# A change to a kernel

A Trainium2 kernel in Tile. Each change is traced through the code before it is run; then its result is given, and at the end why.

## The inputs

From the reference program:

~~~python
D_MODEL = 1024
BATCH = 1
SEQ = 2048
DEPTH = 1
D_MIX = D_MODEL
NORM_EPS = 1e-6
GLA_HEADS = 4
GLA_DK = 64
GLA_DV = 128
GLA_KW = GLA_HEADS * GLA_DK
GLA_VW = GLA_HEADS * GLA_DV
GLA_GATE_RANK = 16
GLA_TAU = 16.0
GLA_CHUNK = 64
RWKV_HEAD = 64
RWKV_W = D_MIX - GLA_VW
RWKV_HEADS = RWKV_W // RWKV_HEAD
RWKV_DECAY_RANK = 64
RWKV_A_RANK = 64
RWKV_GN_EPS = 64e-5
GLA_SPLITS = (GLA_KW, GLA_KW, GLA_VW, GLA_GATE_RANK, GLA_VW)
RWKV_SHIFT_SPLITS = (RWKV_W, RWKV_W, RWKV_W, RWKV_DECAY_RANK, RWKV_A_RANK)
GLA_IN = sum(GLA_SPLITS)
RWKV_SHIFT_W = sum(RWKV_SHIFT_SPLITS)
RWKV_IN = RWKV_SHIFT_W + RWKV_W
IN_WIDTH = GLA_IN + RWKV_IN
GRID_W = 64
CTX_LEN = 256
N_MIXERS = 3
MIX_SHORTCONV = 0
MIX_HYENA = 1
MIX_ATTN = 2
CONV_W = 3
EPS = 1e-6
HY_ORDER = 2
HY_EMB = 33
HY_BANDS = (HY_EMB - 1) // 2
HY_FILTER_HIDDEN = 64
HY_FAST_DECAY = 0.3
HY_SLOW_DECAY = 1.5
HY_TARGET = 1e-2
HEAD_DIM = 128
N_Q_HEADS = D_MODEL // HEAD_DIM
N_KV_HEADS = 2
AXIS_DIM = HEAD_DIM // 2
def setup_inputs(seed=0):
    out = dict(first_inputs(seed))
    for name, value in second_inputs(seed + 1).items():
        if name != "x":
            out[name + "_2"] = value
    return out
def setup_inputs(seed=0):
    import zlib
    import numpy as np
    out = dict(_drawn_inputs(seed))
    spreads = {}
    factors = {'gla_gate_bias': 3.004,
     'rwkv_w_up': 3.572,
     'rwkv_a0': 3.399,
     'rwkv_k_k': 2.676,
     'rwkv_ln_w': 2.889,
     'rwkv_ln_b': 6.505,
     'ada_b_2': 3.568,
     'norm_g_2': 4.091}
    for name, (base, spread) in spreads.items():
        noise = np.random.default_rng([zlib.crc32(name.encode()), seed]).standard_normal(out[name].shape)
        drawn = base * np.exp(spread * noise) if base else spread * noise
        out[name] = jnp.asarray(drawn.astype(out[name].dtype))
    for name, factor in factors.items():
        out[name] = (out[name] * factor).astype(out[name].dtype)
    return out
~~~

## The kernel

This version passes the check below. Parts that the changes do not touch are left out, as marked.

~~~python
import itertools
from contextlib import ExitStack
import concourse.bass as bass
import concourse.tile as tile
from concourse import mybir
from concourse._compat import with_exitstack
F32 = mybir.dt.float32
F32R = mybir.dt.float32r
BF16 = mybir.dt.bfloat16
I32 = mybir.dt.int32
U32 = mybir.dt.uint32
AF = mybir.ActivationFunctionType
OP = mybir.AluOpType
AX = mybir.AxisListType
PSUM = bass.MemoryType.PSUM
DRAM = bass.MemoryType.DRAM
T, D = 2048, 1024
KD = D // 128
NB, TB = 4, 512
NE, CAP = 16, 256
SB, EV, AHEAD = 3, 3, 2
HALF = 21
EPS = 1e-6
fills = itertools.count()
def fill(pool, n):
    name = f"fill{next(fills)}"
    pool.tile([128, n], F32, name=name, tag=name)
def bcast_rows(ap, n):
    return bass.AP(tensor=ap.tensor, offset=ap.offset, ap=[[0, 128], [1, n]])
@with_exitstack
def block_kernel(ctx: ExitStack, tc: tile.TileContext, A: dict, out: bass.AP, dbg=None, upto=99):
    nc = tc.nc
    dbg = dbg or {}
    x = A["x"].rearrange("b t d -> (b t) d")
    out = out.rearrange("b t d -> (b t) d")
    const = ctx.enter_context(tc.tile_pool(name="const", bufs=1))
    dram = ctx.enter_context(tc.tile_pool(name="dram", bufs=1, space=DRAM))
    wp = ctx.enter_context(tc.tile_pool(name="wp", bufs=2))
    ji = const.tile([128, 128], F32)
    nc.gpsimd.iota(ji, pattern=[[1, 128]], base=0, channel_multiplier=-1,
                   allow_small_or_imprecise_dtypes=True)
    ident = const.tile([128, 128], F32)
    nc.vector.tensor_scalar(ident, ji, 0.0, None, op0=OP.is_equal)
    mhalf = const.tile([128, 1], F32)
    nc.vector.memset(mhalf, -0.5)
    def rsqrt(dst, src):
        nc.gpsimd.tensor_tensor(dst, src, mhalf.to_broadcast(list(src.shape)), op=OP.pow)
    def wsplit(src, a, pool=wp, n=512, bufs=3, eng=nc.vector):
        raw = pool.tile([128, a, n // a], F32, name="wraw", tag="wraw", bufs=bufs)
        nc.sync.dma_start(raw, src)
        hi = pool.tile([128, a, n // a], F32R, name="whi", tag="whi", bufs=bufs)
        nc.scalar.activation(hi, raw, AF.Copy)
        lo = pool.tile([128, a, n // a], F32R, name="wlo", tag="wlo", bufs=bufs)
        eng.tensor_tensor(lo, raw, hi, op=OP.subtract)
        return hi, lo
    turns_lo = itertools.cycle((nc.gpsimd, nc.vector))
    def wparts(w, c0, k4):
        return wsplit(w[k4 * 128:k4 * 128 + 512, c0:c0 + 128].rearrange("(k p) c -> p k c", p=128), 4,
                      eng=next(turns_lo))
    def dense(ps, rhs, tick, parts):
        for k4 in range(0, KD, 4):
            hi, lo = parts()
            for k in range(4):
                rh, rl = rhs(k4 + k)
                nc.tensor.matmul(ps, hi[:, k, :], rh, start=(k4 + k == 0), stop=False)
                nc.tensor.matmul(ps, hi[:, k, :], rl, start=False, stop=False)
                nc.tensor.matmul(ps, lo[:, k, :], rh, start=False, stop=(k4 + k == KD - 1))
            tick()
    def row(pool, src, name, **kw):
        t = pool.tile([128, D], F32, name=name, **kw)
        nc.sync.dma_start(t, bcast_rows(src, D))
        return t
    sc = const.tile([128, 8], F32)
    fill(const, 24)
    ones = const.tile([128, 1], F32R)
    nc.scalar.activation(ones, mhalf, AF.Copy, scale=-2.0)
    def modulation(chunks, acc_tile, row_tile, bank):
        for c in chunks:
            acc = acc_tile()
            cols = slice(c * 512, c * 512 + 512)
            for k in range(KD):
                raw = wp.tile([128, 512], F32, name="araw", tag="wraw", bufs=3)
# ... lines 83 to 88 left out
            hi = wp.tile([128, 512], F32R, name="ahi", tag="whi", bufs=3)
            nc.scalar.activation(hi, acc, AF.Copy)
            lo = wp.tile([128, 512], F32R, name="alo", tag="wlo", bufs=3)
# ... lines 92 to 101 left out
    mx = dram.tile([12, 128, T], F32, name="mx")
    wa_d = dram.tile([2, 4, 128, T], F32, name="wa_d")
    gin = dram.tile([8, 128, T], F32, name="gin")
    gcs_d = dram.tile([2, 128, T], F32, name="gcs_d")
    gT = dram.tile([KD, 128, T], F32, name="gT")
    orow = dram.tile([T, D], F32, name="orow")
    mvec = [dram.tile([D], F32, name=f"mvec{i}") for i in range(6)]
    lat_d = dram.tile([T, D], F32, name="lat_d")
    hkeep = {}
    pstk = ctx.enter_context(ExitStack())
    psum = pstk.enter_context(tc.tile_pool(name="psum", bufs=1, space=PSUM))
    def pst(tag, shape, bufs=1):
        return psum.tile(shape, F32, name=tag, tag=tag, bufs=bufs)
    gps = ExitStack()
    with ExitStack() as hps:
        ra = ExitStack()
        cst = ra.enter_context(tc.tile_pool(name="cst", bufs=1))
        rp = ra.enter_context(tc.tile_pool(name="rp", bufs=1))
        hp = hps.enter_context(tc.tile_pool(name="hp", bufs=1, side="right"))
        heads1 = []
        done = [0]
        def norm_rows(src, t0, pool=hp, name="xr"):
            xr = pool.tile([128, D], F32, name=name, bufs=3)
            nc.sync.dma_start(xr, src[t0:t0 + 128])
            sq = hp.tile([128, D], BF16, name="sq", tag="ev", bufs=EV)
            ss = hp.tile([128, 2], F32, name="ss", bufs=2)
            nc.scalar.activation(sq, xr, AF.Square, accum_out=ss[:, 0:1])
            nc.vector.tensor_scalar(ss[:, 0:1], ss[:, 0:1], 1.0 / D, EPS, op0=OP.mult, op1=OP.add)
            rsqrt(ss[:, 1:2], ss[:, 0:1])
            return xr, ss[:, 1:2]
        nw_bc = hp.tile([128, D], F32)
# ... lines 133 to 135 left out
        def over_tokens():
            nw = rp.tile([1, D], F32, name="nw", tag="ar", bufs=3)
            nc.sync.dma_start(nw, A["norm_w"])
            one = rp.tile([1, 128], F32, name="one", tag="Ak", bufs=6)
            nc.vector.memset(one, 1.0)
            for c in range(0, D, 512):
                p = pst("mm", [128, 512], 2)
                nc.tensor.matmul(p, one, nw[:, c:c + 512], start=True, stop=True)
                nc.scalar.activation(nw_bc[:, c:c + 512], p, AF.Copy)
        def fetch(n=3, *where):
            if todo and len(ready) < n:
                xr, rs = norm_rows(x, todo.pop(0), *where)
                if len(todo) >= 4 * (NB - 1):
                    if len(todo) == 4 * NB - 1:
                        over_tokens()
                    nc.vector.scalar_tensor_tensor(xr, xr, rs, nw_bc, op0=OP.mult, op1=OP.mult)
                else:
                    nc.scalar.activation(xr, xr, AF.Copy, scale=rs)
                    nc.gpsimd.tensor_tensor(xr, xr, nw_bc, op=OP.mult)
                ready.append(xr)
# ... lines 156 to 159 left out
        def at(s, rank, step):
            plan.setdefault(s, []).append((rank, step))
        def tick():
            for _, step in sorted(plan.pop(slot[0], ()), key=lambda t: t[0]):
                step()
            slot[0] += 1
            for _ in range(2 if heads1 and done[0] < 4 else 0):
                next(heads1[0])
        def run(stages, s, rank):
            def step():
                d = next(stages, None)
                if d is not None:
                    at(slot[0] + d, rank, step)
                else:
                    chains[0] += rank == 0
            at(s, rank, step)
        hT = [hp.tile([128, KD, TB], F32R, name=f"hT{i}") for i in range(2)]
        for b, p in order:
            if p == "m":
                hkeep[b] = [dram.tile([128, KD, TB], F32, name=f"hk{b}{i}") for i in range(2)]
# ... lines 180 to 197 left out
        for (_, p), (_, after) in zip(order, order[1:] + [(0, "")]):
# ... lines 199 to 207 left out
        def parts():
            while len(wready) < AHEAD:
                piece = next(pieces, None)
                if piece is None:
                    break
                wready.append((piece, wparts(A["w_in"][0], *piece)))
            return wready.pop(0)
# ... lines 215 to 222 left out
        vrow = rp.tile([nv, 128], F32, name="vrow", tag="s", bufs=SB)
# ... lines 224 to 232 left out
        vc = const.tile([128, nv], F32)
        nc.vector.tensor_copy(vc, pv[:, :nv])
        def vcol(nme, i):
            return vc[:, col[nme] + i:col[nme] + i + 1]
        omu = cst.tile([128, 13], F32)
        nc.vector.tensor_scalar(omu, vc[:, :13], -1.0, 1.0, op0=OP.mult, op1=OP.add)
        half = cst.tile([128, 12], F32)
        nc.vector.tensor_scalar(half[:, 0:8], vc[:, 13:21], 0.5, None, op0=OP.mult)
        nc.vector.tensor_scalar(half[:, 8:12], vc[:, 25:29], 0.5, None, op0=OP.mult)
        oka = cst.tile([128, 4], F32)
        nc.vector.tensor_scalar(oka, half[:, 8:12], -1.0, 1.0, op0=OP.mult, op1=OP.add)
        pmod = rp.tile([128, 64], F32, name="pmod", tag="s", bufs=SB)
# ... lines 245 to 247 left out
        amask = cst.tile([128, 128], BF16)
# ... lines 249 to 251 left out
        first = hp.tile([128, 256], BF16)
        nc.vector.memset(first, 1.0)
        nc.vector.memset(first.rearrange("p (c t) -> p c t", t=64)[:, :, 0:1], 0.0)
        def sums(t):
            for o in (0, 256):
                h = t[:, o:o + 256]
                nc.vector.tensor_tensor_scan(h, first, h, 0.0, op0=OP.mult, op1=OP.add)
        hsel = cst.tile([128, 2], F32)
# ... lines 260 to 262 left out
        S = cst.tile([128, 4, 64], F32)
        TX = cst.tile([128, 2, 4, 4, 64], F32)
        LX = cst.tile([128, 1536], F32)
        PR = cst.tile([128, 136], F32)
        WP = cst.tile([128, 2, 4, 64], F32)
        carry = cst.tile([128, 13], F32)
        nc.gpsimd.memset(carry, 0.0)
        Ld = dram.tile([2, 2, 4, 4, 2, 32, 32], F32, name="Ld")
        Xd = dram.tile([2, 2, 2, 4, 4, 2, 32, 32], F32, name="Xd")
# ... lines 272 to 275 left out
        modulate = modulation(range(0, 4), lambda: hp.tile([128, 512], F32, name="acc"), lambda: ev(),
                              lambda: pst("mm", [128, 512], 2))
        def clear():
            nc.vector.memset(S, 0.0)
            nc.gpsimd.memset(TX, 0.0)
        at(6, 0, clear)
        def proj(c0, at=""):
            w = []
            def mine():
                piece, w = parts()
                assert piece[0] == c0
                return w
# ... lines 288 to 313 left out
            return ps
        def pair(c0, after=None):
            ps = [pst(("ss", "pu")[i], [128, TB]) if heads1 else pst("mm", [128, TB], 2) for i in range(2)]
            for k in range(KD):
# ... lines 318 to 334 left out
        raw = rp.tile([128, 512], F32, name="upr", tag="s", bufs=SB)
        nc.scalar.dma_start(raw[0:64], A["rwkv_w_up"][0])
        nc.scalar.dma_start(raw[64:128], A["rwkv_a_up"][0])
        up = [hp.tile([128, 512], F32R, name=f"up{i}") for i in range(2)]
        raw2 = rp.tile([128, 512], F32, name="gur", tag="s", bufs=SB)
# ... lines 340 to 342 left out
        gup = hp.tile([96, 256], F32R, name="gup")
        def prepare():
            nc.scalar.activation(up[0], raw, AF.Copy)
            nc.vector.tensor_sub(up[1], raw, up[0])
            nc.scalar.activation(gup, raw2[0:96, 0:256], AF.Copy)
            nc.vector.tensor_sub(raw2[64:96, 0:256], raw2[64:96, 0:256], gup[64:96])
            nc.scalar.activation(gup[64:96], raw2[64:96, 0:256], AF.Copy)
        at(3, 0, prepare)
        lnw_bc, lnb_bc = (cst.tile([128, 512], F32, name=n) for n in ("lnw", "lnb"))
        def norm_weights():
            nc.sync.dma_start(lnw_bc, bcast_rows(A["rwkv_ln_w"], 512))
            nc.sync.dma_start(lnb_bc, bcast_rows(A["rwkv_ln_b"], 512))
        at(8, 1, norm_weights)
        def ev(n=TB, dt=F32):
            return hp.tile([128, n], dt, name="ev", tag="ev", bufs=EV)
# ... lines 358 to 381 left out
        def decays(b, e):
            nc.scalar.activation(e[0:64], e[0:64], AF.Tanh)
            eh, el = (hp.tile([128, n], F32R, name=f"e{i}")[:, 0:TB] for i, n in enumerate((TB, TB + 120)))
# ... lines 385 to 403 left out
        def others(b, starts, after):
# ... lines 405 to 415 left out
            raw = wp.tile([128, KD, 16], F32, name="gwr", tag="wraw", bufs=3)
            nc.sync.dma_start(raw, A["w_in"][0][:, 1024:1040].rearrange("(k p) c -> p k c", p=128))
            gw = wp.tile([128, KD, 32], F32R, name="gw", tag="whi", bufs=3)
# ... lines 419 to 445 left out
        def gate_sums(b, ps):
            e = hp.tile([96, TB], F32R, name="ev", tag="ev", bufs=EV)
# ... lines 448 to 463 left out
        def start_heads():
            for _ in modulate:
                pass
            ra.close()
            L = dict(shared, gp=gps.enter_context(tc.tile_pool(name="gp", bufs=1, reuse_waits="tile")))
            heads1.append(gla_stages(nc, L))
# ... lines 470 to 491 left out
    op_ = rw.enter_context(tc.tile_pool(name="op", bufs=1, side="right", reuse_waits="tile"))
    wo = []
    for c in range(2):
        for k in range(KD):
            raw = wp.tile([128, 512], F32, name="wraw", tag="wraw", bufs=3)
            nc.sync.dma_start(raw, A["w_out"][0][k * 128:k * 128 + 128, c * 512:c * 512 + 512])
            hi = op_.tile([128, 512], F32R, name=f"wohi{k}{c}")
            nc.scalar.activation(hi, raw, AF.Copy)
            lo = op_.tile([128, 512], F32R, name=f"wolo{k}{c}")
# ... lines 501 to 515 left out
    def bank(tag, shape, bufs):
        return ps2[0].tile(shape, F32, name=tag, tag=tag, bufs=bufs)
# ... lines 518 to 532 left out
    with rw:
        def merged(t0):
            o = op_.tile([128, D], F32, name="o", bufs=2)
            nc.sync.dma_start(o, orow[t0:t0 + 128])
            gt = op_.tile([128, KD, 128], F32, name="gt", bufs=2)
            nc.sync.dma_start(gt, gT[:, :, t0:t0 + 128].rearrange("k p t -> p k t"))
            mT = [op_.tile([128, KD, 128], F32R, name=f"mT{i}", bufs=2) for i in range(2)]
# ... lines 540 to 548 left out
        def heads(n):
            next(gla, None)
            while done[0] < n:
                next(gla)
# ... lines 553 to 555 left out
        for t0 in range(0, T, 128):
            if t0 == T // 2:
# ... lines 558 to 560 left out
                ps2.append(ctx.enter_context(tc.tile_pool(name="ps2", bufs=1, space=PSUM, reuse_waits="tile")))
                h1p = ctx.enter_context(tc.tile_pool(name="h1p", bufs=1, reuse_waits="tile"))
                hlp = hls.enter_context(tc.tile_pool(name="hlp", bufs=1, reuse_waits="tile"))
                hlT[2:4] = [[hlp.tile([128, KD, TB], F32R, name=f"hlT{q}{i}") for i in range(2)]
# ... lines 565 to 574 left out
            x1 = op_.tile([128, D], F32, name="x1", bufs=2)
# ... lines 576 to 593 left out
            if t0 >= T // 2:
                turns = turn_hl(t0 // 128, x1, h1p.tile([128, D], F32, name="hr"), op_, nc.vector)
# ... lines 596 to 599 left out
    yy_d = [dram.tile([KD, 128, TB], F32, name=f"yy_d{q}") for q in range(NB)]
    hl2_d = dram.tile([T, D], F32, name="hl2_d")
    sos = ctx.enter_context(ExitStack())
    sop = sos.enter_context(tc.tile_pool(name="sop", bufs=1, side="right", reuse_waits="tile"))
    with ExitStack() as rc:
        sp = rc.enter_context(tc.tile_pool(name="sp", bufs=1, side="right", reuse_waits="tile"))
        hlT[0:2] = [[(sp if q and i else sop).tile([128, KD, TB], F32R, name=f"hlT{q}{i}") for i in range(2)]
                    for q in range(2)]
        pp = sp.tile([128, T + 32], F32)
# ... lines 609 to 624 left out
        def gates_c(j, qs):
            for q, ps in project(D + 128 * j, qs):
                nc.scalar.activation(pp[:, 1 + q * TB:1 + q * TB + TB], ps, AF.Copy)
        def values(j, qs):
            for q, ps in project(2 * D + 128 * j, qs):
                pq = pp[:, 1 + q * TB:1 + q * TB + TB]
                nc.vector.tensor_mul(pq, ps, pq)
        def conv(j, gates_b):
            for q, ps in gates_b:
                cv = sp.tile([128, TB], F32, name="cv", bufs=3)
                nc.vector.tensor_scalar(cv, pp[:, q * TB:q * TB + TB], cw[:, j:j + 1], None, op0=OP.mult)
                for i in (1, 2):
                    nc.vector.scalar_tensor_tensor(cv, pp[:, q * TB + i:q * TB + i + TB],
                                                   cw[:, 8 * i + j:8 * i + j + 1], cv, op0=OP.mult,
                                                   op1=OP.add)
                nc.vector.tensor_mul(cv, cv, ps)
                nc.sync.dma_start(yy_d[q][j], cv)
                if "yy" in dbg:
                    nc.sync.dma_start(dbg["yy"][j * 128:j * 128 + 128, q * TB:q * TB + TB], cv)
        def conv_parts(yr, yT, t0):
            nc.sync.dma_start(yr, yy_d[t0 // TB][:, :, t0 % TB:t0 % TB + 128].rearrange("k p t -> p k t"))
            nc.scalar.activation(yT[0], yr, AF.Copy)
            nc.vector.tensor_sub(yT[1], yr, yT[0])
        def out_weights(c, k, w):
            raw = wp.tile([128, 512], F32, name="wraw", tag="wraw", bufs=3)
            nc.sync.dma_start(raw, A["sc_w_out_2"][0][k * 128:k * 128 + 128, c * 512:c * 512 + 512])
            nc.vector.tensor_mul(raw, raw, g1[:, c * 512:c * 512 + 512])
            nc.scalar.activation(w[:, 0], raw, AF.Copy)
            nc.vector.tensor_sub(w[:, 1], raw, w[:, 0])
            return w
        def first_tokens(tiles):
            for tt in tiles:
                lr = sop.tile([128, D], F32, name="lr", tag="so", bufs=8)
                nc.sync.dma_start(lr, lat_d[tt * 128:tt * 128 + 128])
                for _ in turn_hl(tt, lr, lr, sp, nc.gpsimd if tt % 2 else nc.vector, tag="cv", bufs=3):
                    pass
# ... lines 661 to 663 left out
        for j in range(KD):
            if j == 0:
# ... lines 666 to 669 left out
                cw_r = sp.tile([24, 128], F32)
# ... lines 671 to 673 left out
                cw = sp.tile([128, 64], F32)
# ... lines 675 to 681 left out
                def so():
                    return sop.tile([128, 512], F32, name="so", tag="so", bufs=8)
                modulate.append(modulation(range(4, 12), so, so, lambda: bank("mm", [128, TB], 6)))
            else:
# ... lines 686 to 689 left out
                else:
                    conv(j, project(128 * j, parts[1]))
                    gb = project(128 * j, parts[0])
                    spare = sop.tile([128, KD, TB], F32R, name="hlT00")
# ... lines 694 to 699 left out
                    for n in ("hlT01", "hlT10"):
                        spare = sop.tile([128, KD, TB], F32R, name=n)
                        wo1 += [out_weights(1, len(wo1) + i, spare[:, 2 * i:2 * i + 2]) for i in range(4)]
            if j == 4:
# ... lines 704 to 710 left out
                router = router_weights(nc, h1p, sop, sop.tile([128, D], F32, name="rsc", tag="so", bufs=8), bank, ident,
                                        A, mvec)
            for k in {5: (0, 1), 6: (2, 3, 4), 7: (5, 6, 7)}.get(j, ()):
                wo.append(out_weights(0, k, sop.tile([128, 2, 512], F32R, name="so", tag="so", bufs=8)))
# ... lines 715 to 717 left out
    ep = ctx.enter_context(tc.tile_pool(name="ep", bufs=1, reuse_waits="tile"))
    with ExitStack() as rd:
        dp = rd.enter_context(tc.tile_pool(name="dp", bufs=1, side="right", reuse_waits="tile"))
        def route(tt, lr, rs):
            h2T = [dp.tile([128, KD, 128], F32R, name=f"h2T{i}", bufs=2 - i) for i in range(2)]
# ... lines 723 to 738 left out
            lp = dp.tile([32, 128], F32, name="lp", bufs=2)
# ... lines 740 to 743 left out
            lg = dp.tile([128, NE], F32, name="lg", bufs=2)
            nc.vector.scalar_tensor_tensor(lg, pl[:, 0:NE], rs(), shrw, op0=OP.mult, op1=OP.add)
            sm = dp.tile([128, 4], F32, name="sm", bufs=2)
            nc.vector.tensor_reduce(sm[:, 0:1], lg, axis=AX.X, op=OP.max)
            nc.vector.tensor_scalar(sm[:, 1:2], sm[:, 0:1], -1.0, None, op0=OP.mult)
            ee = dp.tile([128, NE], F32, name="ee", bufs=2)
# ... lines 750 to 754 left out
            for i, ne in enumerate((4, NE)):
                a8.append(dp.tile([128, NE // ne, ne, 8], F32, name=f"a8{i}", bufs=2))
# ... lines 757 to 760 left out
            for i, rk in enumerate(ranks):
# ... lines 762 to 764 left out
                few = dp.tile([128, 128], BF16, name="few", bufs=2)
                nc.vector.tensor_scalar(few, rk["A"][:, cols], rk["jsh"][:, 0:1].bitcast(F32), 0.0, op0=OP.is_ge,
                                        op1=OP.add, accum_out=rk["first"][:, tt:tt + 1])
            yield
        def product(ps, c, ks):
            for k in ks:
                w = wo[c * KD + k]
                nc.tensor.matmul(ps, yT[0][:, k], w[:, 0], start=(k == 0), stop=False)
                nc.tensor.matmul(ps, yT[0][:, k], w[:, 1], start=False, stop=False)
                nc.tensor.matmul(ps, yT[1][:, k], w[:, 0], start=False, stop=(k == KD - 1))
        def step(*rs):
            for r in rs:
                next(r)
        def scaled(lr, rs, tt, eng):
            h2 = dp.tile([128, D], F32, name="h2", bufs=2)
            if eng is nc.gpsimd:
                nc.scalar.activation(h2, lr, AF.Copy, scale=rs)
                eng.tensor_tensor(h2, h2, G2, op=OP.mult)
            else:
                eng.scalar_tensor_tensor(h2, lr, rs, G2, op0=OP.mult, op1=OP.mult)
            eng.tensor_tensor(h2, h2, sh2, op=OP.add)
            nc.sync.dma_start(hl2_d[tt * 128:tt * 128 + 128], h2)
        idle = iter([0] * 99)
        r1 = r2 = idle
        for tt in range(16):
# ... lines 790 to 792 left out
            else:
                yr = dp.tile([128, KD, 128], F32, name="yr", bufs=2)
                yT = [dp.tile([128, KD, 128], F32R, name=f"yyT{i}", bufs=2) for i in range(2)]
                conv_parts(yr, yT, t0)
            lr = dp.tile([128, D], F32, name="lr", bufs=3)
            nc.sync.dma_start(lr, lat_d[t0:t0 + 128])
            if tt == 0:
                affb = ep.tile([128, 16, NE], F32)
                ranks = [rank_constants(nc, ep, bits, ne) for bits, ne in ((5, 4), (3, NE))]
                cs8 = slot_constants(nc, ep, ji, ident, ranks[1]["grp"])
            ss = dp.tile([128, 4], F32, name="nss", bufs=4)
            rs = ss[:, 3:4]
            now = route(tt, lr, lambda rs=rs: rs)
            for c in range(2):
# ... lines 807 to 813 left out
                junk = dp.tile([128, 512], BF16, name="junk", bufs=2)
# ... lines 815 to 834 left out
    ep = ctx.enter_context(tc.tile_pool(name="ep2", bufs=1, side="right", reuse_waits="tile"))
    experts(nc, tc, locals())
def norm_scale(nc, pool, rsqrt, xr, tag="junk", bufs=1):
    junk = pool.tile([128, D], BF16, name="junk", tag=tag, bufs=bufs)
    ss = pool.tile([128, 2], F32, name="nss", bufs=4)
    nc.scalar.activation(junk, xr, AF.Square, accum_out=ss[:, 0:1])
    nc.vector.tensor_scalar(ss[:, 0:1], ss[:, 0:1], 1.0 / D, EPS, op0=OP.mult, op1=OP.add)
    rsqrt(ss[:, 1:2], ss[:, 0:1])
    return ss[:, 1:2]
def router_weights(nc, pool, rest, scr, bank, ident, A, mvec):
# ... lines 845 to 861 left out
    shrw = rest.tile([128, NE], F32, name="shrw")
    nc.vector.tensor_copy(shrw, pc[:, 0:NE])
    nc.vector.tensor_tensor(rw, rw, cols[:, 0, :, None].to_broadcast([128, KD, NE]), op=OP.mult)
    rwp = pool.tile([128, KD, 2 * NE], F32R, name="rwp")
    nc.scalar.activation(rwp[:, :, 0:NE], rw, AF.Copy)
    nc.vector.tensor_sub(rwp[:, :, NE:2 * NE], rw, rwp[:, :, 0:NE])
    pair = rest.tile([32, NE], F32, name="pair")
    nc.vector.tensor_add(pair, ident[0:32, 0:NE], ident[0:32, NE:2 * NE])
    return rwp, pair, shrw
def rank_constants(nc, ep, bits, ne):
    pid = ep.tile([128, 1], I32, name="pid")
    nc.gpsimd.iota(pid, pattern=[[0, 1]], base=0, channel_multiplier=1)
    ints = ep.tile([128, 4], I32, name="ints")
# ... lines 875 to 878 left out
    fl = ep.tile([128, 3], F32, name="fl")
    nc.vector.tensor_copy(fl, ints[:, 0:3])
    nc.vector.scalar_tensor_tensor(fl[:, 0:1], fl[:, 2:3], 1.0 / ne, fl[:, 0:1], op0=OP.mult, op1=OP.add)
    jsh = ep.tile([128, 30 // bits], I32, name=f"jsh{bits}")
# ... lines 883 to 885 left out
    q8 = ep.tile([128, 16 // ne, ne, 8], F32, name="q8")
    nc.gpsimd.iota(q8, pattern=[[0, 16 // ne], [8, ne], [0, 8]], base=0, channel_multiplier=0,
                   allow_small_or_imprecise_dtypes=True)
    grp = ep.tile([128, 128], F32, name=f"grp{bits}")
    nc.vector.tensor_scalar(grp, q8.rearrange("p a e b -> p (a e b)"), fl[:, 1:2], None, op0=OP.is_equal)
    return dict(A=ep.tile([128, T], F32, name=f"A{bits}"), jsh=jsh, grp=grp, bits=bits,
                first=ep.tile([128, 16], F32, name=f"first{bits}"))
def slot_constants(nc, ep, ji, ident, grp):
    slots = ep.tile([128, CAP], F32, name="slots")
    nc.gpsimd.iota(slots, pattern=[[1, CAP]], base=0, channel_multiplier=0,
                   allow_small_or_imprecise_dtypes=True)
    slotb = ep.tile([128, CAP], BF16, name="slotb")
    nc.vector.tensor_copy(slotb, slots)
    onesr = ep.tile([128, CAP], F32, name="onesr")
    nc.vector.memset(onesr, 1.0)
    bef = ep.tile([128, 128], F32, name="bef")
    nc.vector.scalar_tensor_tensor(bef, ji, 0.0, grp, op0=OP.is_gt, op1=OP.mult)
    aux = ep.tile([128, 16, NE, 5], BF16, name="aux")
    pf = ep.tile([128, 1], F32, name="pf")
# ... lines 905 to 908 left out
    picks = [ep.tile([128, 16, 32], BF16, name=f"picks{i}") for i in range(2)]
    for t in picks:
        nc.vector.memset(t, 0.0)
    four = ep.tile([128, 5], BF16, name="four")
# ... lines 913 to 915 left out
    return dict(slotb=slotb, onesr=onesr, bef=bef, aux=aux, picks=picks, four=four)
def rank_stages(nc, ep, bank, rk, found):
    bits, jsh, A8 = rk["bits"], rk["jsh"], rk["A"]
    K = ep.tile([128, 1], I32, name="K", bufs=2)
    nc.vector.memset(K, 0)
    cand = jsh[:, 0:1]
    junk = ep.tile([128, T], BF16, name="kjunk")
    n = 30 // bits
    for r in range(n):
        cnt = ep.tile([128, 2], F32, name="cnt", bufs=2)
# ... lines 926 to 934 left out
        if r + 1 < n:
            Kj = ep.tile([128, 1], I32, name="Kj", bufs=2)
            nc.vector.tensor_tensor(Kj, K, jsh[:, r + 1:r + 2], op=OP.bitwise_or)
        inc = ep.tile([128, 1], I32, name="inc", bufs=2)
        nc.vector.tensor_scalar(inc, pn[:, 0:1], -1.0, float(1 << (30 - bits - bits * r)), op0=OP.add,
                                op1=OP.mult)
        if r + 1 < n:
            cand = ep.tile([128, 1], I32, name="cand", bufs=2)
            nc.vector.tensor_tensor(cand, Kj, inc, op=OP.bitwise_or)
        K2 = ep.tile([128, 1], I32, name="K", bufs=2)
        nc.vector.tensor_tensor(K2, K, inc, op=OP.bitwise_or)
        K = K2
        yield
    found.append(K.bitcast(F32))
def experts(nc, tc, L):
    ep, bank, ident, affb, out, hl2_d = (L[n] for n in ("ep", "bank", "ident", "affb", "out", "hl2_d"))
    A, wsplit, dram, row, mvec, ranks = (L[n] for n in ("A", "wsplit", "dram", "row", "mvec", "ranks"))
# ... lines 952 to 954 left out
    aT = dram.tile([NE, T], F32, name="aT")
    nc.sync.dma_start(aT, rest["A"][0:128:8])
    As = ep.tile([128, CAP], F32)
    nc.sync.dma_start(As, aT.rearrange("e (j i) -> (e j) i", j=8))
    def places(thr, n):
        gt = ep.tile([128, 2, CAP], F32, name="gt", tag="gt")
        c2 = ep.tile([128, 2], F32, name="c2")
# ... lines 962 to 967 left out
        bs = ep.tile([128, 4], F32, name="bs")
        nc.vector.tensor_copy(bs[0:n], pn[0:n, 0:4])
        nc.vector.tensor_add(bs[0:n, 3:4], bs[0:n, 1:2], bs[0:n, 2:3])
        sc = ep.tile([128, 2, CAP], F32, name="sc", tag="sc")
# ... lines 972 to 975 left out
        pos = ep.tile([128, CAP], F32, name="pos")
# ... lines 977 to 980 left out
        posT = ep.tile([128, 2, n], F32, name=f"posT{n}")
# ... lines 982 to 986 left out
    left = ep.tile([128, 16, NE], F32)
# ... lines 988 to 993 left out
    def others():
        yield from rank_stages(nc, ep, bank, rest, found)
        posT.append(places(found[1], 128))
        yield
    ranking = others()
    g2 = row(ep, mvec[5], "g2")
    def select(e):
# ... lines 1001 to 1004 left out
        for t4 in range(0, 16, 4):
            oh = ep.tile([128, 4, CAP], BF16, name="oh", bufs=4)
# ... lines 1007 to 1012 left out
        sums = ep.tile([128, CAP], BF16, name="sums", bufs=2)
# ... lines 1014 to 1017 left out
        ax = ep.tile([128, 2, 8], F32, name="ax", bufs=2)
        nc.vector.tensor_copy(ax[:, :, 0:5], pi[:, 0:16].rearrange("p (s a) -> p s a", s=2)[:, :, 0:5])
        idx = ep.tile([128, 2], I32, name="idx", bufs=2)
# ... lines 1021 to 1024 left out
        for s in range(2):
            xs.append(ep.tile([128, D], F32, name="xs", bufs=2))
# ... lines 1027 to 1029 left out
    def turn(xs):
        xT = ep.tile([128, KD, 2, CAP], F32R, name="xT", bufs=2)
        for s in range(2):
            for g in range(2):
                p = bank("tr", [128, 4, 128], 2)
                for k in range(4):
                    nc.tensor.transpose(p[:, k, :], xs[s][:, (4 * g + k) * 128:(4 * g + k + 1) * 128], ident)
                hi, lo = (xT[:, 4 * g:4 * g + 4, i, s * 128:s * 128 + 128] for i in range(2))
                nc.scalar.activation(hi, p, AF.Copy)
                end = nc.vector.tensor_sub(lo, p, hi)
        return xT, end
    now = select(0)
    xT, end = turn(now[2])
    for e in range(NE):
# ... lines 1044 to 1047 left out
        hT = [ep.tile([128, KD, CAP], F32R, name=f"hidT{i}", bufs=1) for i in range(2)]
        for f2 in range(4):
            gu = []
            for i, w in enumerate(("moe_w_gate_2", "moe_w_up_2")):
# ... lines 1052 to 1065 left out
                gu.append(ep.tile([128, 2, CAP], F32, name=("gate", "up")[i], tag=("gt", "sc")[i]))
# ... lines 1067 to 1069 left out
            for f in range(2):
                th = ep.tile([128, CAP], F32, name="eth", bufs=2)
# ... lines 1072 to 1078 left out
        ys = [ep.tile([128, D], F32, name="ys", bufs=4) for _ in range(2)]
        for c in range(2):
            cs = slice(c * 512, c * 512 + 512)
            po = [bank("mm", [128, 512], 6) for _ in range(2)]
            for k2 in range(0, KD, 2):
                hi, lo = wsplit(A["moe_w_down_2"][0, e][k2 * 128:k2 * 128 + 256, cs]
                                .rearrange("(k p) c -> p k c", p=128), 2, ep, 1024, 4)
                for s in range(2):
                    ss = slice(s * 128, s * 128 + 128)
                    for i in range(2):
                        k = k2 + i
                        nc.tensor.matmul(po[s], hT[0][:, k, ss], hi[:, i], start=(k == 0), stop=False)
                        nc.tensor.matmul(po[s], hT[0][:, k, ss], lo[:, i], start=False, stop=False)
                        nc.tensor.matmul(po[s], hT[1][:, k, ss], hi[:, i], start=False, stop=(k == KD - 1))
            for s in range(2):
                nc.vector.scalar_tensor_tensor(ys[s][:, cs], po[s], ax[:, s, 6:7], g2[:, cs], op0=OP.mult,
                                               op1=OP.mult)
        added = [nc.gpsimd.indirect_dma_start(out=out, in_=ys[s], in_offset=None, compute_op=OP.add,
                                              out_offset=bass.IndirectOffsetOnAxis(ap=idx[:, s:s + 1], axis=0))
                 for s in range(2)]
        tc.declare_no_dep(added[1].ins, added[0].ins, reason="an expert takes a token once")
def rwkv_tiles(rp):
    def tmp(name, shape=(128, 4, 128), bufs=1):
        return rp.tile(list(shape), F32, name=name, tag=name, bufs=bufs)
    def scr(name, shape=(128, 4, 128), tag="s", bufs=SB):
        return rp.tile(list(shape), F32, name=name, tag=tag, bufs=bufs)
    return tmp, scr
def rwkv_prepare(nc, blk, q, Ap, L):
    rp, pst, ident, vcol = L["rp"], L["pst"], L["ident"], L["vcol"]
    mx, wa_d, half, oka = L["mx"], L["wa_d"], L["half"], L["oka"]
    hsel, amask = (L[n] for n in ("hsel", "amask"))
    Ld, rsqrt, lnb_bc = L["Ld"], L["rsqrt"], L["lnb_bc"]
    T4 = [128, 4, 128]
    tmp, scr = rwkv_tiles(rp)
    def c64(t):
        return t.rearrange("p a (c t) -> p a c t", t=64)
    t0 = blk * 256 + q * 128
    r, k, v = (tmp("rkv"[j], T4, 2 - j // 2) for j in range(3))
    for j, d in ((1, k), (0, r), (2, v)):
        nc.sync.dma_start(d, mx[4 * j:4 * j + 4, :, t0:t0 + 128].rearrange("a p t -> p a t"))
    cs, ta = tmp("cs"), tmp("ta")
    for g, d in enumerate((cs, ta)):
        nc.sync.dma_start(d, wa_d[g, :, :, t0:t0 + 128].rearrange("a p t -> p a t"))
    yield 2
# ... lines 1123 to 1128 left out
    GC = tmp("GC", [128, 4, 2], 4)
# ... lines 1130 to 1133 left out
    km = tmp("km")
# ... lines 1135 to 1162 left out
    ar = tmp("ar", [128, 4, 2, 2, 64], 3)
    nc.vector.tensor_mul(ar[:, :, :, 0, :], c64(kk), Ep8[:, :, :, 0:64])
    nc.vector.tensor_mul(ar[:, :, :, 1, :], c64(r), Ep8[:, :, :, 1:65])
    nc.vector.tensor_scalar(ta, ta, -0.5, -0.5, op0=OP.mult, op1=OP.add)
    nc.vector.tensor_mul(ta, ta, kk)
    nc.vector.tensor_mul(ta, ta, En)
    nc.vector.tensor_mul(km, km, En)
    tok = {}
    for nme, s in (("ks", km), ("bs", ta), ("v", v)):
        yield 2 if nme == "ks" else 1
        pT = pst("rp", T4, 3)
        for p in range(4):
            nc.tensor.transpose(pT[:, p, :], s[:, p, :], ident)
        for c in range(2):
            tok[nme, c] = tmp("t" + nme, [128, 4, 64], 6)
            for h in range(2):
                o = h if nme != "bs" else 1 - h
                nc.scalar.activation(tok[nme, c][o * 64:o * 64 + 64],
                                     pT[c * 64:c * 64 + 64, :, h * 64:h * 64 + 64], AF.Copy)
# ... lines 1182 to 1187 left out
    for c in range(2):
        yield 1
        pA = [pst("rp", T4, 3) for _ in range(2)]
        for p in range(4):
            for i, s in enumerate((km, ta)):
                for h in range(2):
                    hs, o = slice(h * 64, h * 64 + 64), 64 * (h ^ i)
                    nc.tensor.matmul(pA[i][o:o + 64, p, :], s[hs, p, c * 64:c * 64 + 64],
                                     ar[hs, p, c].rearrange("p a t -> p (a t)"),
                                     start=True, stop=True)
        ent = {}
        ent["Ak"] = tmp("Ak", T4, 6)
        nc.vector.tensor_mul(ent["Ak"], pA[0], amask[:, None, :].to_broadcast(T4))
        for a, bufs in ((0, 4), (1, 6)):
            ent["Ab" + str(a)] = tmp("Ab" + str(a), [128, 4, 64], bufs)
            cs_ = slice(64 * a, 64 * a + 64)
            nc.vector.tensor_mul(ent["Ab" + str(a)], pA[1][:, :, cs_],
                                 amask[:, None, cs_].to_broadcast([128, 4, 64]))
        for h in range(2):
            for bl in range(2):
                o = (1 - h) * 64 + bl * 32
                nc.sync.dma_start(Ld[blk % 2, bl, 2 * q + c, :, h].rearrange("p s t -> s p t"),
                                  ent["Ab0"][o:o + 32, :, bl * 32:bl * 32 + 32])
        ent.update(ar=ar, c=c, GC=GC, bo=bo, **{n: tok[n, c] for n in ("ks", "bs", "v")})
        Ap.append(ent)
def rwkv_chain(nc, blk, Ap, L):
    rp, pst = L["rp"], L["pst"]
    S, TX, Ld, Xd = (L[n] for n in ("S", "TX", "Ld", "Xd"))
    orow, rsqrt, dbg, lnw_bc = (L[n] for n in ("orow", "rsqrt", "dbg", "lnw_bc"))
    T4 = [128, 4, 128]
    tmp, scr = rwkv_tiles(rp)
    TT = TX[:, blk % 2]
    Lx = L["LX"][:, 0:1024].rearrange("u (i m) -> u i m", m=32)
    X = L["LX"][:, 1024:1536].rearrange("u (i m) -> u i m", m=16)
# ... lines 1222 to 1237 left out
    for o in (0, 1):
        us = slice(64 * o, 64 * o + 64)
        nc.sync.dma_start(Xc.rearrange("b c p h (m o) i -> (b c p h) m o i", o=2)[:, :, o], Lx[us, 0:16])
        nc.sync.dma_start(Xr[:, 512 * o:512 * o + 512], X[64 * o:64 * o + 32].rearrange("u i m -> u (i m)"))
    Xr = Xr.rearrange("(c p h) (o i m) -> h o i (c p) m", p=4, h=2, o=2, m=16)
    TM = tmp("TM", [128, 4, 4, 32])
    def TM1(o):
        return TM[o:o + 32].rearrange("i c p m -> i (c p m)").rearrange("i (o u m) -> i o u m", o=2, m=16)
    for bl in range(2):
        for h in range(2):
            o = h * 64 + bl * 32
            nc.sync.dma_start(TT[o:o + 32, :, :, bl * 32:bl * 32 + 32].rearrange("m c p i -> m (c p) i"),
                              Xc[bl, :, :, h].rearrange("c p m i -> m (c p) i"))
        for h in range(2):
            o = (1 - h) * 64 + bl * 32
            if bl:
                nc.sync.dma_start(TM[o:o + 32], Xc[bl, :, :, h].rearrange("c p m i -> m c p i"))
            else:
                for w in range(2):
                    nc.sync.dma_start(TM1(o)[:, w], Xr[h, w])
    yield 3
    pP = pst("pu", [128, 4, 4, 32])
    for c in range(4):
        for p in range(4):
            for h in range(2):
                o = (1 - h) * 64
                nc.tensor.matmul(pP[o + 32:o + 64, c, p, :], Ap[c]["Ab0"][o:o + 32, p, 32:64],
                                 TM1(o)[:, :, 4 * c + p, :].rearrange("i o m -> i m o"), start=True, stop=True)
    P = scr("P", [128, 4, 4, 32], "c", 1)
    for h in range(2):
        o = h * 64 + 32
        nc.scalar.activation(P[o:o + 32], pP[o:o + 32], AF.Copy)
    yield 1
    pQ = pst("pu", [128, 16, 32])
    for c in range(4):
        for p in range(4):
            for h in range(2):
                o = (1 - h) * 64 + 32
                nc.tensor.matmul(pQ[h * 64:h * 64 + 32, c * 4 + p, :], P[o:o + 32, c, p, :], TM[o:o + 32, c, p, :],
                                 start=True, stop=True)
    for h in range(2):
        nc.vector.tensor_copy(TT[h * 64:h * 64 + 32].rearrange("m c p t -> m (c p) t")[:, :, 32:64],
                              pQ[h * 64:h * 64 + 32])
    halves = [slice(0, 64), slice(64, 128)]
    V4 = [128, 4, 64]
    for c in range(4):
        yield 1
        e = Ap[c]
        ar = e["ar"][:, :, e["c"]]
        px, py = pst("pu", V4), pst("wy", V4)
        for i in range(2):
            for p in range(4):
                for t, o in enumerate((px, py)):
                    for h, hs in enumerate(halves):
                        w = (e["Ak"][hs, p, t * 64:t * 64 + 64], ar[hs, p, t])[i]
                        nc.tensor.matmul(o[halves[h ^ t], p, :], w, (e["v"], S)[i][hs, p, :],
                                         start=(i == 0 and p == 0), stop=(i == 1 and t == 0),
                                         skip_group_check=True)
        W = L["WP"][:, c % 2]
        nc.scalar.activation(W, px, AF.Copy)
        yield 1
        pu, pS = pst("pu", V4), pst("ss", V4)
        for p in range(4):
            for h, hs in enumerate(halves):
                nc.tensor.matmul(pS[hs, p, :], e["ks"][hs, p, :], e["v"][hs, p, :], start=(p == 0), stop=False,
                                 skip_group_check=True)
            for h, hs in enumerate(halves):
                nc.tensor.matmul(pu[halves[1 - h], p, :], TT[hs, c, p, :], W[hs, p, :], start=True, stop=True)
        U = tmp("U", V4, 2)
        nc.vector.tensor_copy(U, pu)
        yield 1
        for p in range(4):
            for h in range(2):
                us = halves[1 - h]
                nc.tensor.matmul(pS[halves[h], p, :], e["bs"][us, p, :], U[us, p, :], start=False,
                                 stop=True, skip_group_check=True)
            for us in halves[::-1]:
                nc.tensor.matmul(py[us, p, :], e["Ab1"][us, p, :], U[us, p, :], start=False,
                                 stop=True, skip_group_check=True)
        nc.vector.tensor_add(S, pS, S)
        nc.vector.tensor_mul(S, S, e["GC"][:, :, e["c"]:e["c"] + 1].to_broadcast(V4))
        if c % 2 == 0:
            Y = tmp("Y", [128, 512], 1)
        Yc = Y[halves[c % 2]].rearrange("t (p h v) -> t p h v", p=4, h=2)
        for h in range(2):
            nc.scalar.activation(Yc[:, :, h], py[halves[1 - h]], AF.Copy)
        if c % 2 == 1:
            t0 = blk * 256 + (c // 2) * 128
            if "y" in dbg:
                nc.sync.dma_start(dbg["y"][t0:t0 + 128], Y)
            y8 = Y.rearrange("p (h v) -> p h v", v=64)
            st = tmp("st", [128, 4, 8], 2)
# ... lines 1330 to 1336 left out
            nc.vector.tensor_scalar(st[:, 1], st[:, 1], 1.0 / 64, 64e-5, op0=OP.mult, op1=OP.add)
            rsqrt(st[:, 2], st[:, 1])
            nc.vector.tensor_tensor(y8, y8, st[:, 2, :, None].to_broadcast([128, 8, 64]), op=OP.mult)
            nc.vector.tensor_mul(Y, Y, lnw_bc)
            nc.vector.tensor_add(Y, Y, e["bo"])
            nc.sync.dma_start(orow[t0:t0 + 128, 512:1024], Y)
def gla_stages(nc, L):
    gp, A, ji = L["gp"], L["A"], L["ji"]
    gmask = gp.tile([128, 128], U32)
    nc.vector.tensor_scalar(gmask, ji, 0.0, None, op0=OP.is_ge)
    nc.vector.memset(gmask[0:64, 64:128], 0)
    gnw_bc = gp.tile([128, 128], F32)
    nc.sync.dma_start(gnw_bc, bcast_rows(A["gla_norm_w"], 128))
    Sg = [[gp.tile([128, 128], F32, name=f"Sg{i}{g}") for g in range(2)] for i in range(2)]
    gsc = [gp.tile([128, 2, 2, 128], F32, name=f"gsc{i}") for i in range(2)]
    for t in Sg[0] + gsc:
        nc.gpsimd.memset(t, 0.0)
    L = dict(L, gmask=gmask, gnw_bc=gnw_bc, Sg=Sg, gsc=gsc)
# ... lines 1355 to 1364 left out
def gla_gates(nc, b, gates, L):
    qin, kin, kst, dec = gates
    gp, gin, gcs_d = L["gp"], L["gin"], L["gcs_d"]
    def tmp(name, shape=(128, TB), bufs=1):
        return gp.tile(list(shape), F32, name=name, tag=name, bufs=bufs)
    def scr(name, shape=(128, TB)):
        return gp.tile(list(shape), F32, name=name, tag="gs", bufs=4)
# ... lines 1372 to 1402 left out
def gla_block(nc, b, gates, L):
    gp, pst, ident = L["gp"], L["pst"], L["ident"]
    gin, gmask, Sg, gsc, gnw_bc = (L[n] for n in ("gin", "gmask", "Sg", "gsc", "gnw_bc"))
    orow, rsqrt, dbg = L["orow"], L["rsqrt"], L["dbg"]
    qin, kin, kst, dec = gates
    def tmp(name, shape=(128, TB), bufs=1):
        return gp.tile(list(shape), F32, name=name, tag=name, bufs=bufs)
    for tt in range(4):
# ... lines 1411 to 1417 left out
        V = tmp("gV", (128, 4, 128), 2)
# ... lines 1419 to 1454 left out
        O = tmp("gO", (128, 4, 128), 2)
# ... lines 1456 to 1460 left out
        for h in range(4):
            junk = gp.tile([128, 128], BF16, name="gjunk", bufs=2)
# ... lines 1463 to 1471 left out
_INS = ['x', 'norm_w', 'w_in', 'gla_gate_up', 'gla_gate_bias', 'gla_norm_w', 'rwkv_mu', 'rwkv_w0',
# ... lines 1473 to 1475 left out
_OUTS = [((1, 2048, 1024), 'float32')]
def kernel(**inputs):
# ... lines 1478 to 1483 left out
    arrays, args = {}, {}
    for name in _INS:
        a = _np.ascontiguousarray(inputs[name])
        arrays[f"in_{name}_dram"] = a
        args[name] = nc.dram_tensor(f"in_{name}_dram", a.shape, _mybir.dt.from_np(a.dtype),
                                    kind="ExternalInput").ap()
    outs = []
    for i, (shape, dtype) in enumerate(_OUTS):
        dt = _mybir.dt.from_np(_np.dtype(dtype))
        outs.append(nc.dram_tensor(f"out_{i}_dram", shape, dt, kind="ExternalOutput").ap())
# ... lines 1494 to 1499 left out
~~~

## The check

Each version is built for the chip and then run in the instruction-level simulator with its race detector on. The run must end, and the outputs must be finite and agree with the reference within bounds. A version can fail by a data race, a semaphore race, a deadlock, NaN or inf, wrong values, a read of memory that it has not written, or a refusal by the build. The simulator fills memory that was never written with NaN and refuses most reads of bytes that still belong to an earlier tile. Tile gives a tile its slot at its first write; tiles of one tag take their slots in the order in which the code first writes them, while other ready work may be reordered; a deadlock over slots is found when the kernel is built. The race detector takes semaphore waits and drains, with what follows from them, as order. Queue order serves between TensorE's matmuls and transposes, except in the row-tile case below; on another engine it does not order a compute instruction's write after an earlier compute instruction's read, whatever the distance. It also counts as data races, when nothing orders them, two engines on one PSUM bank and 32-partition quadrant, reads included; two matmuls from different row tiles of one tiling mode into one bank and quadrant; and two Pool instructions in which different Q7 cores both read or both write the same 16 partitions, the cores being counted from each operand's start partition. A wait on an engine's compute instruction covers its earlier compute instructions. Most reads of SBUF or PSUM bytes last written under another tensor's name are refused, padding included.

## Change 1, to the kernel above

~~~diff
--- before.py
+++ after.py
@@ -1097,6 +1097,12 @@
                                               out_offset=bass.IndirectOffsetOnAxis(ap=idx[:, s:s + 1], axis=0))
                  for s in range(2)]
         tc.declare_no_dep(added[1].ins, added[0].ins, reason="an expert takes a token once")
+def burst(nc, tc, products):
+    with ExitStack() as after:
+        for n, (args, kw) in enumerate(products):
+            m = nc.tensor.matmul(*args, **kw, skip_group_check=True)
+            if n == 0:
+                after.enter_context(tc.issue_after(m.ins))
 def rwkv_tiles(rp):
     def tmp(name, shape=(128, 4, 128), bufs=1):
         return rp.tile(list(shape), F32, name=name, tag=name, bufs=bufs)
@@ -1188,13 +1194,14 @@
     for c in range(2):
         yield 1
         pA = [pst("rp", T4, 3) for _ in range(2)]
+        products = []
         for p in range(4):
-            for i, s in enumerate((km, ta)):
+            for i, s in ((1, ta), (0, km)):
                 for h in range(2):
                     hs, o = slice(h * 64, h * 64 + 64), 64 * (h ^ i)
-                    nc.tensor.matmul(pA[i][o:o + 64, p, :], s[hs, p, c * 64:c * 64 + 64],
-                                     ar[hs, p, c].rearrange("p a t -> p (a t)"),
-                                     start=True, stop=True)
+                    products.append(((pA[i][o:o + 64, p, :], s[hs, p, c * 64:c * 64 + 64],
+                                      ar[hs, p, c].rearrange("p a t -> p (a t)")), dict(start=True, stop=True)))
+        burst(nc, L["tc"], products)
         ent = {}
         ent["Ak"] = tmp("Ak", T4, 6)
         nc.vector.tensor_mul(ent["Ak"], pA[0], amask[:, None, :].to_broadcast(T4))
@@ -1213,7 +1220,7 @@
 def rwkv_chain(nc, blk, Ap, L):
     rp, pst = L["rp"], L["pst"]
     S, TX, Ld, Xd = (L[n] for n in ("S", "TX", "Ld", "Xd"))
-    orow, rsqrt, dbg, lnw_bc = (L[n] for n in ("orow", "rsqrt", "dbg", "lnw_bc"))
+    orow, rsqrt, dbg, lnw_bc, tc = (L[n] for n in ("orow", "rsqrt", "dbg", "lnw_bc", "tc"))
     T4 = [128, 4, 128]
     tmp, scr = rwkv_tiles(rp)
     TT = TX[:, blk % 2]
@@ -1257,24 +1264,28 @@
                     nc.sync.dma_start(TM1(o)[:, w], Xr[h, w])
     yield 3
     pP = pst("pu", [128, 4, 4, 32])
-    for c in range(4):
+    products = []
+    for c in reversed(range(4)):
         for p in range(4):
-            for h in range(2):
-                o = (1 - h) * 64
-                nc.tensor.matmul(pP[o + 32:o + 64, c, p, :], Ap[c]["Ab0"][o:o + 32, p, 32:64],
-                                 TM1(o)[:, :, 4 * c + p, :].rearrange("i o m -> i m o"), start=True, stop=True)
+            for o in (0, 64):
+                products.append(((pP[o + 32:o + 64, c, p, :], Ap[c]["Ab0"][o:o + 32, p, 32:64],
+                                  TM1(o)[:, :, 4 * c + p, :].rearrange("i o m -> i m o")),
+                                 dict(start=True, stop=True)))
+    burst(nc, tc, products)
     P = scr("P", [128, 4, 4, 32], "c", 1)
     for h in range(2):
         o = h * 64 + 32
         nc.scalar.activation(P[o:o + 32], pP[o:o + 32], AF.Copy)
     yield 1
     pQ = pst("pu", [128, 16, 32])
+    products = []
     for c in range(4):
         for p in range(4):
             for h in range(2):
                 o = (1 - h) * 64 + 32
-                nc.tensor.matmul(pQ[h * 64:h * 64 + 32, c * 4 + p, :], P[o:o + 32, c, p, :], TM[o:o + 32, c, p, :],
-                                 start=True, stop=True)
+                products.append(((pQ[h * 64:h * 64 + 32, c * 4 + p, :], P[o:o + 32, c, p, :], TM[o:o + 32, c, p, :]),
+                                 dict(start=True, stop=True)))
+    burst(nc, tc, products)
     for h in range(2):
         nc.vector.tensor_copy(TT[h * 64:h * 64 + 32].rearrange("m c p t -> m (c p) t")[:, :, 32:64],
                               pQ[h * 64:h * 64 + 32])
@@ -1285,35 +1296,38 @@
         e = Ap[c]
         ar = e["ar"][:, :, e["c"]]
         px, py = pst("pu", V4), pst("wy", V4)
+        products = []
         for i in range(2):
             for p in range(4):
                 for t, o in enumerate((px, py)):
                     for h, hs in enumerate(halves):
-                        w = (e["Ak"][hs, p, t * 64:t * 64 + 64], ar[hs, p, t])[i]
-                        nc.tensor.matmul(o[halves[h ^ t], p, :], w, (e["v"], S)[i][hs, p, :],
-                                         start=(i == 0 and p == 0), stop=(i == 1 and t == 0),
-                                         skip_group_check=True)
+                        w = (ar[hs, p, t], e["Ak"][hs, p, t * 64:t * 64 + 64])[i]
+                        products.append(((o[halves[h ^ t], p, :], w, (S, e["v"])[i][hs, p, :]),
+                                         dict(start=(i == 0 and p == 0), stop=(i == 1 and t == 0))))
+        burst(nc, tc, products)
         W = L["WP"][:, c % 2]
         nc.scalar.activation(W, px, AF.Copy)
         yield 1
         pu, pS = pst("pu", V4), pst("ss", V4)
+        products = []
         for p in range(4):
             for h, hs in enumerate(halves):
-                nc.tensor.matmul(pS[hs, p, :], e["ks"][hs, p, :], e["v"][hs, p, :], start=(p == 0), stop=False,
-                                 skip_group_check=True)
+                products.append(((pS[hs, p, :], e["ks"][hs, p, :], e["v"][hs, p, :]), dict(start=(p == 0), stop=False)))
             for h, hs in enumerate(halves):
-                nc.tensor.matmul(pu[halves[1 - h], p, :], TT[hs, c, p, :], W[hs, p, :], start=True, stop=True)
+                products.append(((pu[halves[1 - h], p, :], TT[hs, c, p, :], W[hs, p, :]), dict(start=True, stop=True)))
+        products.insert(0, products.pop(2))
+        burst(nc, tc, products)
         U = tmp("U", V4, 2)
         nc.vector.tensor_copy(U, pu)
         yield 1
+        products = []
         for p in range(4):
-            for h in range(2):
-                us = halves[1 - h]
-                nc.tensor.matmul(pS[halves[h], p, :], e["bs"][us, p, :], U[us, p, :], start=False,
-                                 stop=True, skip_group_check=True)
-            for us in halves[::-1]:
-                nc.tensor.matmul(py[us, p, :], e["Ab1"][us, p, :], U[us, p, :], start=False,
-                                 stop=True, skip_group_check=True)
+            for o, w in ((pS, e["bs"]), (py, e["Ab1"])):
+                for h, hs in enumerate(halves):
+                    us = halves[1 - h]
+                    products.append(((o[hs if o is pS else us, p, :], w[us, p, :], U[us, p, :]),
+                                     dict(start=False, stop=True)))
+        burst(nc, tc, products)
         nc.vector.tensor_add(S, pS, S)
         nc.vector.tensor_mul(S, S, e["GC"][:, :, e["c"]:e["c"] + 1].to_broadcast(V4))
         if c % 2 == 0:
~~~

### Trace

1. Hunks in order.
- a. New `burst`: issues a list of matmuls with `skip_group_check=True`, and enters `tc.issue_after(m.ins)` after the first.
- b. `rwkv_prepare`: the `pA[0]`, `pA[1]` matmuls (tag `rp`, 3 bufs) go through `burst`, with i=1 before i=0. New lookup `L["tc"]`.
- c. `rwkv_chain` unpacks `tc` from `L`.
- d. `pP` (tag `pu`): c reversed, `o` in (0, 64). `pQ` (tag `pu`): same order, through `burst`.
- e. `px` (`pu`), `py` (`wy`): the `S` products now come first, the `v` products second. `pu`/`pS` (`ss`): product 2 moves to the front. Final group: rewritten loop.

2. `burst` and the name `tc`. The added edges are NoSync edges from later TensorE instructions to the first matmul of the list, which is traced earlier. They point backwards in trace order, so they form no cycle alone. The `ExitStack` closes inside `burst`, so no `yield` falls within the block. `L["tc"]` depends on how `L` is built; those lines are left out, and nothing is concluded from them.

3. Hunk b, by hand. For p=0: i=1,h=0: rows 0:64, `o = 64`, `pA[1][64:128]`. i=1,h=1: rows 64:128, `pA[1][0:64]`. i=0,h=0: rows 0:64, `pA[0][0:64]`. i=0,h=1: rows 64:128, `pA[0][64:128]`. Each half of each bank keeps one row tile for every p, so no two row tiles share a bank and quadrant. Every product has `start=True, stop=True` into its own `p` columns. The Trainium skill, PSUM — Partial Sum Buffer, states that such a start clears the written-bits of the bank on the quadrants written and leaves the data; nothing accumulates here, so order does not change values. [128,4,128] fp32 is 2048 bytes, one bank.

4. Can the first-write swap deadlock on `rp`? `pA[1]` is now written before `pA[0]`. Both are live in one burst, which takes 2 of 3 slots. For c=1 the new `pA[1]` can take the third slot; the new `pA[0]` needs a slot freed by `nc.vector.tensor_mul(ent["Ak"], pA[0], ...)` or the `Ab` multiplies of c=0, which depend on c=0 matmuls traced earlier. The number of slots held together is still two, and no reader waits on a later matmul.

5. Hunk d, `pP`. Old `o = (1 - h) * 64` gave 64, 0; the new loop gives 0, 64, the same set. o=0: rows 0:32 into partitions 32:64. o=64: rows 64:96 into 96:128. Trips c=3,p=0 (`4*c+p` = 12) to c=0,p=3 (index 3) cover all 16 column blocks of 32, 512 columns. One row tile per quadrant. The copies `P[32:64]`, `P[96:128]` read exactly those partitions. `pQ`: h=0 takes rows 96:128 into 0:32, h=1 takes rows 32:64 into 64:96, unchanged. Both close on disjoint single-matmul groups.

6. Hunk e, `px`/`py`. Pairing: i=0 gives `ar[hs, p, t]` with `S`; i=1 gives `e["Ak"]` with `e["v"]`. These are the old pairs in swapped order. `S` is written by `nc.vector.memset(S, 0.0)` in `clear`, then by the `tensor_mul` of the previous chunk; Tile tracks that read.
Flags: i=0,p=0 has four starts: px[0:64] (rows 0:64), px[64:128] (rows 64:128), py[64:128] (rows 0:64), py[0:64] (rows 64:128). Each start clears a different bank and quadrant pair. i=0, p=1..3 have no start and must find clear bits, so they must run after the p=0 start of their half, and no start may follow them.
Does that order hold? The `issue_after` edge pins everything behind product 0 only, the start of px[0:64]. For the other three halves the order rests on the order in which the products are traced. All i=0 products read `ar` and `S`. `S` is written whole by one instruction; `ar[:, :, :, 0]` and `ar[:, :, :, 1]` are each written whole across p. So for one t and h the p=0 product is ready no later than p=1..3 and is traced earlier. The i=1 products write the same elements as their i=0 partners and follow them by write dependence. The Trainium skill, TensorE: Matmul & The Clock Gate, states that matmuls start and end in program order, so the queue order is the order of the PSUM writes. Sum: ar·S overwrites, Ak·v adds; two addends commute.

7. `pu`/`pS`. The list for p=0 is pS[0:64], pS[64:128], pu[64:128] (h=0), pu[0:64] (h=1). `pop(2)` moves pu[64:128], p=0, which reads `TT[0:64]` and `W[0:64]`, to the front. It has `start=True` in the `pu` bank, a different bank from `ss`, so the `pS` bits are untouched. The `pS` starts at p=0 still precede p=1..3 in each half. `ks` and `v` halves are each written by one activation across all p, so readiness does not split by p. The `pS` products now queue behind a product that needs `W` and the `pu` slot. `W` comes from `nc.scalar.activation(W, px, AF.Copy)`, which also frees the single `pu` slot and depends on no `pS` product. No cycle arises inside the chain.

8. Final group. For `pS`: output `hs = halves[h]`, weights `e["bs"][us]`, `U[us]`, as before. For `py`: output `us`, h=0 gives halves[1], h=1 gives halves[0], the order of the old `halves[::-1]`. Bits: `pS` columns were set in step 7, `py` columns in step 6, with no later start in `ss` or `wy` from these lines, so both add.
Row tiles: pS[0:64] was written from rows 0:64 and is now written from rows 64:128; py[64:128] from rows 0:64, now from rows 64:128. Queue order does not serve here. What orders them? The later products read `U`, written by `nc.vector.tensor_copy(U, pu)`, which waits on the last `pu` matmul; a wait on it covers earlier TensorE instructions. In the list the last product is pu[0:64], p=3, and every `pS` product precedes it. With the burst, the `pS` products become issuable only after product 0, together with the `pu` products, and follow trace order, so the last `pu` product stays behind them. The `py` products precede `W`'s wait only up to the last `px` product; the last `py` products are covered by the `U` wait.

9. Weighing. No certain fault is found: operands and partitions match the old products, and each start precedes the non-start writes of its half. Possible faults, ranked: the unseen `tc` key at build; a scheduler order that puts a `pS` product after the last `pu` product, giving a row-tile race in `ss`. The riskiest access is the row-64:128 accumulation into pS[0:64], closed by `nc.vector.tensor_copy(U, pu)`. The version is expected to pass.

Verdict before the run: it passes the check (chance of passing: 74 in 100).

### Result

The version passed the check. It also gave the right result on a Trainium2 chip.

## Why change 1 passed

A near version failed with a data race:

~~~text
PsumBankConflict: PSUM bank conflict (core 0): PE WRITE(ss_2727) and the earlier PE WRITE(ss_2727) both use PSUM bank 7, partitions 0-31, and nothing orders them: the earlier instruction is PE instruction #1256 and engine PE is only synchronized with PE instructions through #1255. PSUM collision: two Tensor Engine matmuls from different row tiles (stationary operands at SBUF partitions 0 and 64, tiling mode 64x64) write the same PSUM bank quadrant (partitions 0-63 and 0-63) without ordering. The PE array runs different row tiles of one tiling mode concurrently; on trn2 this is NRT error 1004 (PSUM_COLLISION) at 4 or more fp32 columns per matmul and silently wrong sums at 1-2 columns.
[cut]
~~~

From that version to this one:

~~~diff
--- before.py
+++ after.py
@@ -1313,7 +1313,8 @@
         for p in range(4):
             for h, hs in enumerate(halves):
+                products.append(((pS[hs, p, :], e["ks"][hs, p, :], e["v"][hs, p, :]), dict(start=(p == 0), stop=False)))
+            for h, hs in enumerate(halves):
                 products.append(((pu[halves[1 - h], p, :], TT[hs, c, p, :], W[hs, p, :]), dict(start=True, stop=True)))
-            for h, hs in enumerate(halves):
-                products.append(((pS[hs, p, :], e["ks"][hs, p, :], e["v"][hs, p, :]), dict(start=(p == 0), stop=False)))
+        products.insert(0, products.pop(2))
         burst(nc, tc, products)
         U = tmp("U", V4, 2)
~~~

The weak spot is the bank of tag `ss`. `pS[0:64]` is written first by the `e["ks"]` products from rows 0:64, then by the `e["bs"]` products from rows 64:128. The message states the rule: two matmuls from different row tiles of one tiling mode into one bank and quadrant need an order. The Trainium skill, PSUM — Partial Sum Buffer, says the same of the chip.

The order comes from `nc.vector.tensor_copy(U, pu)`. It waits on the last `pu` product, the `bs` products wait for `U`, and the check lets a wait cover earlier TensorE instructions only. In this version the list ends, at p=3, with two `pS` products and then two `pu` products, so every `pS` product is covered. `products.pop(2)` moves only p=0's first `pu` product to the front.

The near version put `pu` before `pS` for each p, so p=3's two `pS` products followed the last `pu` product. The message fits: synchronized through #1255, earlier write #1256, the next instruction, on partitions 0-63 with stationary operands at 0 and 64. The pair is likely p=3's `pS[0:64]` `ks` product and the first `bs` product. The original kernel was protected by the same pS-before-pu order.

The trace in hindsight. The forecast was right. Step 8 decided it: it named the row-tile change on `pS[0:64]`, the `U` copy that orders it, and the need for every `pS` product to precede the last `pu` product, which is the order the near version broke. Step 2 left the `tc` key to left-out lines; the build settles that it exists. Step 8 assumed that the scheduler keeps the `pS` products ahead of the last `pu` product; the passing run bears this out for this build.

To carry over. When matmuls are reordered and a PSUM bank and quadrant is later written from another row tile, find the matmul that the intervening cross-engine wait names, and check that every earlier write to that bank and quadrant is queued before it.
